# A change to a kernel

A Trainium2 kernel in Tile for eight cores. Each change is traced through the code before it is run; then its result is given, and at the end why.

## The inputs

From the reference program:

~~~python
D_MODEL = 2048
BATCH = 1
SEQ = 512
DEPTH = 1
CHUNK = 64
N_META = 16
QB = 128
N_BUCKETS = 32
MAX_DISTANCE = 128
A_HEADS = 8
A_HEAD_DIM = 128
KV_RANK = 256
IDX_HEADS = 16
IDX_DIM = 64
TOPK_MAX = 256
B_HEADS = 8
B_QK_DIM = 64
B_V_DIM = 128
A_WIDTH = A_HEADS * A_HEAD_DIM
B_WIDTH = B_HEADS * B_V_DIM
IN_SIZES = (A_WIDTH, KV_RANK, A_WIDTH, IDX_HEADS * IDX_DIM, IDX_DIM, IDX_HEADS,
            2 * B_HEADS * B_QK_DIM, 2 * B_HEADS * B_QK_DIM, B_WIDTH, B_WIDTH,
            D_MODEL, D_MODEL)
IN_WIDTH = (3 * A_WIDTH + KV_RANK + IDX_HEADS * IDX_DIM + IDX_DIM + IDX_HEADS
            - A_WIDTH + 4 * B_HEADS * B_QK_DIM + 2 * B_WIDTH + 2 * D_MODEL)
EPS = 1e-6
kernel_name = "chunk_causal_dsa_diffattn_gated_hybrid"
_drawn_inputs = setup_float32
def setup_float32(seed: int = 0) -> dict:
    key = jax.random.key(0)
    ks = jax.random.split(key, 18)
    f32 = jnp.float32
    nrm = lambda k, shape, s: jax.random.normal(k, shape, f32) * s
    L = DEPTH
    return {
        "x": nrm(ks[0], (BATCH, SEQ, D_MODEL), 1.0),
        "meta_tokens": nrm(ks[1], (N_META, D_MODEL), 1.0),
        "rel_bias": nrm(ks[2], (N_BUCKETS, A_HEADS + B_HEADS), 0.5),
        "pre_norm_w": 1.0 + nrm(ks[3], (L, D_MODEL), 0.02),
        "w_in": nrm(ks[4], (L, D_MODEL, IN_WIDTH), D_MODEL ** -0.5),
        "kv_norm_w": 1.0 + nrm(ks[5], (L, KV_RANK), 0.02),
        "w_uk": nrm(ks[6], (L, KV_RANK, A_HEADS, A_HEAD_DIM), KV_RANK ** -0.5),
        "w_uv": nrm(ks[7], (L, KV_RANK, A_HEADS, A_HEAD_DIM), KV_RANK ** -0.5),
        "idx_k_norm_w": 1.0 + nrm(ks[8], (L, IDX_DIM), 0.02),
        "idx_k_norm_b": nrm(ks[9], (L, IDX_DIM), 0.02),
        "diff_lambda": nrm(ks[10], (L, 4, B_QK_DIM), 0.1),
        "diff_subln_w": 1.0 + nrm(ks[11], (L, B_V_DIM), 0.02),
        "w_o_a": nrm(ks[12], (L, A_WIDTH, D_MODEL), A_WIDTH ** -0.5),
        "w_o_b": nrm(ks[13], (L, B_WIDTH, D_MODEL), B_WIDTH ** -0.5),
        "w_out": nrm(ks[14], (L, D_MODEL, D_MODEL), D_MODEL ** -0.5),
        "post_norm_w": 1.0 + nrm(ks[15], (L, D_MODEL), 0.02),
    }
def setup_float32(seed=0):
    import zlib
    import numpy as np
    out = dict(_drawn_inputs(seed))
    spreads = {}
    factors = {'kv_norm_w': 8.0,
     'idx_k_norm_w': 4.185,
     'idx_k_norm_b': 4.735,
     'diff_subln_w': 3.893,
     'post_norm_w': 3.881}
    for name, (base, spread) in spreads.items():
        noise = np.random.default_rng([zlib.crc32(name.encode()), seed]).standard_normal(out[name].shape)
        drawn = base * np.exp(spread * noise) if base else spread * noise
        out[name] = __import__('jax').numpy.asarray(drawn.astype(out[name].dtype))
    for name, factor in factors.items():
        out[name] = (out[name] * factor).astype(out[name].dtype)
    return out
def setup_inputs():
    return {k: jnp.asarray(v).astype(jnp.bfloat16) for k, v in setup_float32(0).items()}
~~~

## The kernel

This version passes the check below.

~~~python
import math
import numpy as np
import ml_dtypes
import concourse.bass as bass
from concourse import mybir
from concourse.replica_groups import PhysicalAddress, get_dma_mask_from_physical, logical_to_physical_core_id
BF = mybir.dt.bfloat16
F16 = mybir.dt.float16
F32 = mybir.dt.float32
ACT = mybir.ActivationFunctionType
OP = mybir.AluOpType
GROUP = [list(range(8))]
EPS = 1e-6
NEG = -1e30
T = 528
MAX8 = (("core_a", "core_b", "hbm"))
def input_shard_spec():
    return {
        "x": (None, MAX8, None),
        "w_uk": (None, None, MAX8, None),
        "w_uv": (None, None, MAX8, None),
        "w_o_a": (None, None, MAX8),
        "w_o_b": (None, None, MAX8),
        "w_out": (None, None, MAX8),
        "post_norm_w": (None, MAX8),
    }
def _onehot():
    rel = np.arange(-527, 129)
    n = np.abs(rel)
    large = 8 + np.floor(np.log(np.maximum(n, 1) / 8.0) / math.log(16.0) * 8 + 1e-9).astype(int)
    b = np.where(rel > 0, 16, 0) + np.where(n < 8, n, np.minimum(large, 15))
    oh = np.zeros((32, 656), np.float32)
    oh[b, np.arange(656)] = 1.0
    return oh.astype(ml_dtypes.bfloat16)
def _rankmask():
    m = np.zeros((8, T), np.float32)
    for c in range(8):
        m[c, 80 + 64 * c:] = NEG
    return m
def kernel(tc, ins, outs):
    with tc.sbuf_pool(name="sb", bufs=1) as sb, tc.psum_pool(name="ps", bufs=1) as ps, tc.manual_schedule():
        _body(tc, ins, outs, sb, ps)
def _body(tc, ins, outs, sb, ps):
    nc = tc.nc
    x = ins["x"]
    w_in = ins["w_in"]
    ds = bass.ds
    pe, act, dve, pool = nc.tensor, nc.scalar, nc.vector, nc.gpsimd
    c_ident = nc.inline_tensor(np.eye(128, dtype=np.float32), "c_ident")
    c_onehot = nc.inline_tensor(_onehot(), "c_onehot")
    c_rmask = nc.inline_tensor(_rankmask(), "c_rmask")
    fd = nc.dram_tensor("fd", [128, 656], BF)
    fd2 = nc.dram_tensor("fd2", [128, 656], BF)
    def mm_ps(dt=F32):
        return ps.tile([128, 512 if dt == F32 else 1024], dt, tag="mm", bufs=3, name="mmps")
    def s_ps(dt=F32):
        return ps.tile([128, 1024], dt, tag="s", bufs=2, name="sps")
    def po_ps():
        return ps.tile([128, 512], F32, tag="po", bufs=1, name="pops")
    def rsq(dst, src, n, p0, p1, w=1):
        dve.tensor_scalar(dst, src, 1.0 / n, EPS, OP.mult, OP.add)
        pool.tensor_tensor(dst, dst, mhalf[p0:p1, 0:w], OP.pow)
    kto = sb.tile([128, 2, 64], F16, tag="w1", bufs=4, name="kto")
    kto2 = sb.tile([128, 2, 64], F16, name="kto2")
    own = sb.tile([80, 2048], BF, tag="t4", bufs=1, name="own")
    nc.sync.dma_start(out=own[0:64, :], in_=x[0])
    nc.sync.dma_start(out=own[64:80, :], in_=ins["meta_tokens"][:, :])
    idf = sb.tile([128, 128], F32, name="idf")
    act.dma_start(out=idf[:], in_=c_ident[:, :])
    gin = sb.tile([16, 128], BF, name="gin")
    act.dma_start(out=gin[:], in_=ins["pre_norm_w"][0].rearrange("(k p) -> k p", p=128))
    wr = w_in[0].rearrange("(k p) c -> p k c", p=128)
    w_ck = sb.tile([128, 16, 256], BF, tag="wo", bufs=1, name="w_ck")
    nc.sync.dma_start(out=w_ck[:], in_=wr[:, :, 1024:1280])
    w_iq = []
    for c in range(4):
        w = sb.tile([128, 4, 1104], BF, tag="w2", bufs=4, name="w_iq")
        nc.sync.dma_start(out=w[:], in_=wr[:, 4 * c:4 * c + 4, 2304:3408])
        w_iq.append(w)
        if c == 1:
            pid = nc.sync.partition_id()
            rbc = sb.tile([32, 2], BF, name="rbc")
            nc.sync.dma_start(out=rbc[:, 0:1], in_=ins["rel_bias"][:, ds(pid, 1)])
            nc.sync.dma_start(out=rbc[:, 1:2], in_=ins["rel_bias"][:, ds(pid + 8, 1)])
            oneh = sb.tile([32, 656], BF, name="oneh")
            nc.sync.dma_start(out=oneh[:], in_=c_onehot[:, :])
    def win_cols(base, width):
        return w_in[0, :, ds(base + pid * width, width)].rearrange("(k p) c -> p k c", p=128)
    def w1(base, nm):
        w = sb.tile([128, 16, 128], BF, tag="w1", bufs=4, name=nm)
        nc.sync.dma_start(out=w[:], in_=win_cols(base, 128))
        return w
    def w2(src, nm):
        w = sb.tile([128, 16, 256], BF, tag="w2", bufs=4, name=nm)
        nc.sync.dma_start(out=w[:], in_=src)
        return w
    w_kb = w1(4432, "w_kb")
    w_vb = sb.tile([128, 16, 128], BF, tag="w1", bufs=4, name="w_vb")
    w_zb = sb.tile([128, 16, 128], BF, tag="w1", bufs=4, name="w_zb")
    rmask = sb.tile([64, T], F32, name="rmask")
    nc.sync.dma_start(out=rmask[:], in_=c_rmask[ds(pid, 1), :].broadcast_to([64, T]))
    scr = sb.tile([128, 8], F32, name="scr")
    dve.memset(scr[:], 0.0)
    act.activation(scr[:, 0:4], scr[:, 4:8], ACT.Exp)
    kvw = sb.tile([80, 256], BF, name="kvw")
    act.dma_start(out=kvw[:], in_=ins["kv_norm_w"][0].partition_broadcast(80))
    iknw = sb.tile([80, 64], BF, name="iknw")
    act.dma_start(out=iknw[:], in_=ins["idx_k_norm_w"][0].partition_broadcast(80))
    iknb = sb.tile([80, 64], BF, name="iknb")
    act.dma_start(out=iknb[:], in_=ins["idx_k_norm_b"][0].partition_broadcast(80))
    zeros = sb.tile([128, 512], F16, name="zeros")
    dve.memset(zeros[:], 0.0)
    onesf = sb.tile([80, 128], F32, name="onesf")
    dve.memset(onesf[:], 1.0)
    mhalf = sb.tile([128, 8], F32, name="mhalf")
    dve.memset(mhalf[:], -0.5)
    idb = sb.tile([128, 128], BF, name="idb")
    idh = sb.tile([128, 128], F16, name="idh")
    gT = sb.tile([128, 16], F32, name="gT")
    uT = sb.tile([128, 16, T], F16, tag="big", bufs=1, name="uT")
    uhl = sb.tile([128, 16, 2, 80], F16, name="uhl")
    hr64 = sb.tile([64, 8, 256], BF, name="hr64")
    KT = sb.tile([128, 4, T], F16, name="KT")
    SMr = sb.tile([64, 8, T], BF, name="SMr")
    def warm(n):
        for i in range(n):
            pe.matmul(pw_[:], zeros[:, 0:128], zeros[:], start=True, stop=True)
    with tc.collective(replica_groups=GROUP, shared_outs=[uT[:], hr64[:], KT[:], SMr[:]], sems=5) as cc:
        sem = cc.sems
        spq = s_ps()
        spk = s_ps()
        pik = spk[:, 0:512]
        pw_ = po_ps()
        for g in range(2):
            pe.matmul(spq[:, 512 * g:512 * g + 512], zeros[:, 0:128], zeros[:], start=True, stop=False, skip_group_check=True)
        warm(5)
        dve.tensor_copy(idb[:], idf[:])
        pg = mm_ps(BF)
        pe.transpose(pg[:, 0:16], gin[:], idb[0:16, 0:16])
        dve.tensor_copy(gT[:], pg[:, 0:16])
        sqa = sb.tile([80, 1056], BF, tag="L", bufs=4, name="sqa")
        sqb = sb.tile([80, 992], BF, tag="L", bufs=4, name="sqb")
        st_own = sb.tile([80, 2], F32, name="st_own")
        act.activation(sqa[:], own[:, 0:1056], ACT.Square, accum_out=st_own[:, 0:1])
        dve.tensor_tensor_reduce(sqb[:], own[:, 1056:2048], own[:, 1056:2048], 1.0, 0.0, OP.mult, OP.add, st_own[:, 1:2])
        tmpf = sb.tile([128, 4, 320], F32, tag="t5", bufs=1, name="tmpf")
        tv = [tmpf[:, c, :].rearrange("p (k f) -> p k f", k=4) for c in range(4)]
        def t1(c):
            p = mm_ps(BF)
            for k in range(4):
                pe.transpose(p[:, 80 * k:80 * k + 80], own[:, 128 * (4 * c + k):128 * (4 * c + k) + 128], idb[0:80, 0:80])
            dve.tensor_tensor(tv[c], p[:, 0:320].rearrange("p (k f) -> p k f", k=4),
                              gT[:, 4 * c:4 * c + 4].unsqueeze(2).broadcast_to([128, 4, 80]), OP.mult)
        dve.tensor_tensor(st_own[:, 0:1], st_own[:, 0:1], st_own[:, 1:2], OP.add)
        rsq(st_own[:, 0:1], st_own[:, 0:1], 2048, 0, 80)
        t1(0)
        t1(1)
        diag = sb.tile([80, 80], F32, name="diag")
        dve.tensor_scalar(diag[:], idf[0:80, 0:80], st_own[:, 0:1], None, OP.mult)
        warm(3)
        pr = mm_ps()
        pe.matmul(pr[:, 0:80], onesf[:], diag[:], start=True, stop=True)
        t1(2)
        Rb = sb.tile([128, 80], F32, name="Rb")
        dve.tensor_copy(Rb[:], pr[:, 0:80])
        warm(2)
        def t2(c):
            dve.tensor_tensor(tv[c], tv[c], Rb[:].unsqueeze(1).broadcast_to([128, 4, 80]), OP.mult)
            act.copy(uhl[:, 4 * c:4 * c + 4, 0, :], tv[c])
        t2(0)
        t1(3)
        for c in range(1, 4):
            t2(c)
        for c in range(4):
            dve.tensor_tensor(uhl[:, 4 * c:4 * c + 4, 1, :], tv[c], uhl[:, 4 * c:4 * c + 4, 0, :], OP.subtract)
        dve.tensor_copy(idh[:], idf[:])
        act.copy(uT[:, :, 0:16], uhl[:, :, 0, 64:80])
        for h in range(2):
            inc = cc.remote_dma_broadcast_einops(uT[:, 8 * h:8 * h + 8, 16:T], uhl[:, 8 * h:8 * h + 8, 0, 0:64],
                                                 remote_sem=sem[0], repeat="R p k c -> S p k (R c)")
        cc.wait_inc(sem[0], 2 * inc, acquire=[uT[:, :, 16:T]])
        pck = mm_ps()
        for hl in range(2):
            for k in range(16):
                pe.matmul(pck[0:80, 0:256], uhl[:, k, hl, :], w_ck[:, k, :], start=hl + k == 0, stop=hl + k == 16)
        st_c = sb.tile([80, 1], F32, name="st_c")
        jk = sb.tile([80, 256], F32, name="jk")
        act.activation(jk[:], pck[0:80, 0:256], ACT.Square, accum_out=st_c[:])
        rsq(st_c[:], st_c[:], 256, 0, 80)
        pk = sb.tile([80, 4, 128], F16, name="pk")
        dve.scalar_tensor_tensor(pk[:, 2:4, :].rearrange("p a b -> p (a b)"), pck[0:80, 0:256], st_c[:, 0:1], kvw[:], OP.mult, OP.mult)
        def send_keys(f0, i, src):
            p = mm_ps(F16)
            for f in range(2):
                pe.transpose(p[:, 80 * f:80 * f + 80], pk[:, f0 + f, :], idh[0:80, 0:80])
            pv = p[:, 0:160].rearrange("p (f c) -> p f c", f=2)
            dve.tensor_copy(src[:], pv[:, :, 0:64])
            act.copy(KT[:, f0:f0 + 2, 0:16], pv[:, :, 64:80])
            inc = cc.remote_dma_broadcast_einops(KT[:, f0:f0 + 2, 16:T], src[:], remote_sem=sem[i], repeat="R p f c -> S p f (R c)")
            cc.wait_inc(sem[i], inc, acquire=[KT[:, f0:f0 + 2, 16:T]])
        for c in range(4):
            for k in range(4):
                for hl in range(2):
                    pe.matmul(pik[0:80, 0:80], uhl[:, 4 * c + k, hl, :], w_iq[c][:, k, 1024:1104], start=c + k + hl == 0, stop=c + k + hl == 7)
            for R in range(8):
                for k in range(4):
                    pe.matmul(spq[:, 128 * R:128 * R + 128], w_iq[c][:, k, 128 * R:128 * R + 128],
                              uhl[:, 4 * c + k, :, 0:64], start=False, stop=c + k == 6, skip_group_check=True)
        iw2 = sb.tile([128, 8], F32, name="iw2")
        iwb = sb.tile([64, 8], F32, name="iwb")
        iwv = pik[0:64, 64:80].rearrange("p (j e h) -> p j e h", j=4, e=2)
        dve.tensor_copy(iw2[0:64, :].rearrange("p (j h) -> p j h", j=4), iwv[:, :, 0, :])
        mu = sb.tile([80, 2], F32, name="mu")
        ikc = sb.tile([80, 64], F32, name="ikc")
        dve.tensor_scalar(ikc[:], pik[0:80, 0:64], -1.0 / 64, None, OP.mult, OP.add, accum_out=mu[:, 0:1])
        dve.tensor_copy(iwb[:].rearrange("p (j h) -> p j h", j=4), iwv[:, :, 1, :])
        pi = mm_ps()
        pe.matmul(pi[64:128, 0:8], idf[0:64, 0:64], iwb[:], start=True, stop=True)
        dve.tensor_scalar(ikc[:], pik[0:80, 0:64], mu[:, 0:1], None, OP.add)
        act.activation(jk[:, 0:64], ikc[:], ACT.Square, accum_out=mu[:, 1:2])
        rsq(mu[:, 1:2], mu[:, 1:2], 64, 0, 80)
        dve.scalar_tensor_tensor(ikc[:], ikc[:], mu[:, 1:2], iknw[:], OP.mult, OP.mult)
        dve.tensor_tensor(ikc[:], ikc[:], iknb[:], OP.add)
        dve.tensor_copy(pk[:, 0, 0:64], ikc[:])
        dve.tensor_copy(pk[:, 0, 64:128], ikc[:])
        for e in range(2):
            dve.tensor_tensor(pk[:, 1, 64 * e:64 * e + 64], ikc[:], pk[:, 0, 0:64], OP.subtract)
        act.copy(iw2[64:128, :], pi[64:128, 0:8])
        rb2 = sb.tile([32, 2, 128], BF, name="rb2")
        dve.tensor_copy(rb2[:], rbc[:].unsqueeze(2).broadcast_to([32, 2, 128]))
        F = []
        for i, dr in ((1, fd), (0, fd2)):
            fsb = sb.tile([128, 656], BF, tag="fsb", bufs=2, name="fsb")
            for c0, c1 in ((0, 512), (512, 656)):
                pf = mm_ps()
                pe.matmul(pf[:, 0:c1 - c0], rb2[:, i, :], oneh[:, c0:c1], start=True, stop=True)
                act.copy(fsb[:, c0:c1], pf[:, 0:c1 - c0])
            nc.sync.dma_start(out=dr[:, :], in_=fsb[:])
            Ft = sb.tile([128, T], BF, name="F%d" % i)
            F.append(Ft)
        FB, FA = F
        send_keys(0, 2, kto)
        send_keys(2, 3, kto2)
        inc = cc.remote_dma_broadcast_einops(hr64[:], own[0:64, :].rearrange("p (s c) -> p s c", s=8),
                                             remote_sem=sem[1], rearrange="R p S c -> S p R c")
        cc.wait_inc(sem[1], inc, acquire=[hr64[:]])
        iqr = sb.tile([128, 8, 2, 64], F16, name="iqr")
        for g in range(2):
            pq = spq[:, 512 * g:512 * g + 512].rearrange("p (r h q) -> p r h q", r=4, h=2)
            iql = sb.tile([128, 4, 64], F32, tag="iql", bufs=2, name="iql")
            act.copy(iql[:], pq[:, :, 1, :])
            dve.tensor_tensor(iql[:], pq[:, :, 0, :], iql[:], OP.add)
            act.copy(iqr[:, 4 * g:4 * g + 4, 0, :], iql[:])
            dve.tensor_tensor(iqr[:, 4 * g:4 * g + 4, 1, :], iql[:], iqr[:, 4 * g:4 * g + 4, 0, :], OP.subtract)
        w_qb = sb.tile([128, 16, 128], BF, tag="w1", bufs=4, name="w_qb")
        nc.sync.dma_start(out=w_qb[:], in_=win_cols(3408, 128))
        nc.sync.dma_start(out=FB[:], in_=bass.AP(tensor=fd, offset=127, ap=[[655, 128], [1, T]]))
        nc.sync.dma_start(out=FA[:], in_=bass.AP(tensor=fd2, offset=127, ap=[[655, 128], [1, T]]))
        nc.sync.dma_start(out=w_vb[:], in_=win_cols(5456, 128))
        nc.sync.dma_start(out=w_zb[:], in_=win_cols(6480, 128))
        lp = sb.tile([128, 4, 64], BF, name="lp")
        nc.sync.dma_start(out=lp[:], in_=ins["diff_lambda"][0].partition_broadcast(128))
        slw = sb.tile([128, 128], BF, name="slw")
        nc.sync.dma_start(out=slw[:], in_=ins["diff_subln_w"][0].partition_broadcast(128))
        wuk = sb.tile([128, 2, 128], BF, name="wuk")
        nc.sync.dma_start(out=wuk[:], in_=ins["w_uk"][0, :, 0, :].rearrange("(k p) c -> p k c", p=128))
        wuv = sb.tile([128, 2, 128], BF, name="wuv")
        nc.sync.dma_start(out=wuv[:], in_=ins["w_uv"][0, :, 0, :].rearrange("(k p) c -> p k c", p=128))
        w_qa = w1(0, "w_qa")
        w_gb = w2(win_cols(9552, 256), "w_gb")
        w_za = w1(1280, "w_za")
        w_ga = w2(win_cols(7504, 256), "w_ga")
        w_o = sb.tile([128, 16, 256], BF, tag="w2", bufs=4, name="w_o")
        nc.sync.dma_start(out=w_o[:, 0:8, :], in_=ins["w_o_b"][0].rearrange("(k p) c -> p k c", p=128))
        nc.sync.dma_start(out=w_o[:, 8:16, :], in_=ins["w_o_a"][0].rearrange("(k p) c -> p k c", p=128))
        w_ou = w2(ins["w_out"][0].rearrange("(k p) c -> p k c", p=128), "w_ou")
        pw = sb.tile([128, 256], BF, name="pw")
        nc.sync.dma_start(out=pw[:], in_=ins["post_norm_w"][0].partition_broadcast(128))
        hres = sb.tile([128, 4, 256], BF, name="hres")
        for e in range(2):
            nc.sync.dma_start(out=hres[64 * e:64 * e + 64, :, :], in_=hr64[:].rearrange("p (t e) c -> p t e c", e=2)[:, :, e, :])
        qb = sb.tile([128, 512], F16, name="qb")
        kb = sb.tile([128, T], F16, name="kb")
        vb = sb.tile([128, 5, 128], F16, name="vb")
        qa = sb.tile([128, 512], F16, name="qa")
        ka = sb.tile([128, T], F16, name="ka")
        va = sb.tile([128, 5, 128], F16, name="va")
        szb = sb.tile([128, 4, 128], F16, name="szb")
        sza = sb.tile([128, 4, 128], F16, name="sza")
        sgb = sb.tile([128, 2, 512], F16, name="sgb")
        sga = sb.tile([128, 2, 512], F16, name="sga")
        later = []
        def colmm(w, done):
            p = mm_ps()
            for q in range(4):
                for k in range(4 * q, 4 * q + 4):
                    pe.matmul(p[:], w[:, k, :], uT[:, k, 16:T], start=k == 0, stop=k == 15)
                if q == 3:
                    done(p)
                yield
        def tokmm(w, done):
            p = mm_ps()
            for s in range(4):
                for k in range(16):
                    pe.matmul(p[:, 128 * s:128 * s + 128], uT[:, k, 16 + 128 * s:144 + 128 * s], w[:, k, :], start=k == 0, stop=k == 15)
                if s == 3:
                    done(p)
                yield
        def scaled(dst, sc_):
            return lambda p: act.activation(dst, p[:], ACT.Copy, scale=sc_)
        def meta_mm(fn, dst, M):
            p = mm_ps()
            for k in range(16):
                fn(p, k)
            act.copy(dst, p[0:M, 0:16] if M == 128 else p[0:16, 0:128])
        def silu2(sz):
            def done(p):
                th = sb.tile([128, 512], F16, tag="th", bufs=2, name="th")
                szf = sz[:].rearrange("p t d -> p (t d)")
                act.activation(th[:], p[:], ACT.Tanh, scale=0.5)
                act.copy(szf, p[:])
                later.append(lambda: dve.scalar_tensor_tensor(szf, th[:], 1.0, szf, OP.add, OP.mult))
            return done
        def sig(g, m):
            def done(p):
                act.activation(g[:, m, :], p[:], ACT.Tanh, scale=0.5)
                later.append(lambda: dve.tensor_scalar(g[:, m, :], g[:, m, :], 0.5, 0.5, OP.mult, OP.add))
            return done
        def flush():
            for fn in later:
                fn()
            later.clear()
        def kvA():
            p = s_ps()
            for n in range(2):
                for k in range(2):
                    pe.matmul(p[:, 512 * n:512 * n + 264], wuk[:, k, :], KT[:, 2 + k, 264 * n:264 * n + 264], start=k == 0, stop=k == 1)
            act.copy(ka[:].rearrange("p (n f) -> p n f", n=2), p[:].rearrange("p (n f) -> p n f", n=2)[:, :, 0:264])
            p = mm_ps()
            p0 = mm_ps()
            for k in range(2):
                pe.matmul(p0[0:16, 0:128], KT[:, 2 + k, 0:16], wuv[:, k, :], start=k == 0, stop=k == 1)
            for s in range(4):
                for k in range(2):
                    pe.matmul(p[:, 128 * s:128 * s + 128], KT[:, 2 + k, 16 + 128 * s:144 + 128 * s], wuv[:, k, :], start=k == 0, stop=k == 1)
            act.activation(va[:, 1:5, :].rearrange("p a b -> p (a b)"), p[:], ACT.Copy, scale=0.5)
            act.activation(va[0:16, 0, :], p0[0:16, 0:128], ACT.Copy, scale=0.5)
        def chain():
            yield from colmm(w_kb, lambda p: act.copy(kb[:, 16:T], p[:]))
            meta_mm(lambda p, k: pe.matmul(p[:, 0:16], w_kb[:, k, :], uT[:, k, 0:16], start=k == 0, stop=k == 15), kb[:, 0:16], 128)
            yield
            yield from colmm(w_qb, scaled(qb[:], 0.125))
            yield from tokmm(w_vb, lambda p: act.copy(vb[:, 1:5, :].rearrange("p a b -> p (a b)"), p[:]))
            meta_mm(lambda p, k: pe.matmul(p[0:16, 0:128], uT[:, k, 0:16], w_vb[:, k, :], start=k == 0, stop=k == 15), vb[0:16, 0, :], 16)
            yield
            yield from tokmm(w_zb, silu2(szb))
            yield from colmm(w_qa, scaled(qa[:], 128.0 ** -0.5))
            yield from tokmm(w_za, silu2(sza))
            yield from colmm(w_gb[:, :, 0:128], sig(sgb, 0))
            yield from colmm(w_gb[:, :, 128:256], sig(sgb, 1))
            yield from colmm(w_ga[:, :, 0:128], sig(sga, 0))
            yield from colmm(w_ga[:, :, 128:256], sig(sga, 1))
        it = chain()
        def f(n):
            for _ in range(n):
                next(it, None)
        acc = sb.tile([128, T], F32, name="acc")
        for j in range(4):
            sp = [s_ps(), s_ps()]
            for hp in range(2):
                for n in range(2):
                    for a, b in ((0, 0), (1, 0), (0, 1)):
                        for e in range(2):
                            pe.matmul(sp[hp][64 * e:64 * e + 64, 512 * n:512 * n + 264],
                                      iqr[64 * hp:64 * hp + 64, 2 * j + e, a, :],
                                      KT[64 * hp:64 * hp + 64, b, 264 * n:264 * n + 264],
                                      start=(a, b) == (0, 0), stop=(a, b) == (0, 1), skip_group_check=True)
            for hp in range(2):
                rl = sb.tile([128, T], F32, tag="L", bufs=4, name="rl")
                act.activation(rl[:].rearrange("p (n f) -> p n f", n=2),
                               sp[hp][:].rearrange("p (n f) -> p n f", n=2)[:, :, 0:264], ACT.Relu)
                h = 2 * j + hp
                if h == 0:
                    dve.tensor_scalar(acc[:], rl[:], iw2[:, 0:1], None, OP.mult)
                else:
                    dve.scalar_tensor_tensor(acc[:], rl[:], iw2[:, h:h + 1], acc[:], OP.mult, OP.add)
            f((0, 1, 1, 1)[j])
        fold = sb.tile([128, 64], F32, name="fold")
        dve.tensor_tensor(fold[:], idf[:, 0:64], idf[:, 64:128], OP.add)
        dve.memset(FB[0:64, 464:528], NEG)
        f(2)
        pfold = s_ps()
        for n in range(2):
            pe.matmul(pfold[0:64, 512 * n:512 * n + 264], fold[:], acc[:, 264 * n:264 * n + 264], start=True, stop=True)
        sc = sb.tile([64, T], F32, name="sc")
        stk = sb.tile([64, 8], F32, name="stk")
        pfv = pfold[0:64, :].rearrange("p (n f) -> p n f", n=2)[:, :, 0:264]
        scv = sc[:].rearrange("p (n f) -> p n f", n=2)
        dve.tensor_scalar(scv, pfv, 1.0, None, OP.mult, OP.min, accum_out=stk[:, 0:1])
        dve.tensor_tensor_reduce(sc[:], sc[:], rmask[:], 1.0, -3e38, OP.add, OP.max, stk[:, 1:2])
        dve.tensor_tensor(stk[:, 2:3], stk[:, 1:2], stk[:, 0:1], OP.subtract)
        dve.tensor_scalar(stk[:, 2:3], stk[:, 2:3], 1e-20, None, OP.max)
        dve.reciprocal(stk[:, 2:3], stk[:, 2:3])
        dve.tensor_scalar(sc[:], sc[:], stk[:, 0:1], stk[:, 2:3], OP.subtract, OP.mult)
        NST = 18
        tt = stk[:, 3:4]
        cnt = stk[:, 4:5]
        dve.memset(tt, 0.5)
        scj = sb.tile([64, T], BF, name="scj")
        state = [0]
        def count():
            dve.tensor_scalar(scj[:], sc[:], tt, None, OP.is_ge, OP.add, accum_out=cnt)
        def step(n=1):
            for _ in range(n):
                i = state[0]
                if i >= NST:
                    return
                st = 2.0 ** -(i + 2)
                dve.tensor_scalar(cnt, cnt, 131.5, 2 * st, OP.is_ge, OP.mult)
                dve.scalar_tensor_tensor(tt, cnt, -st, tt, OP.add, OP.add)
                if i < NST - 1:
                    count()
                state[0] = i + 1
        count()
        def pieces(t):
            w = 144 + 128 * t
            return [(0, w)] if w <= 512 else [(0, 264), (264, 264)]
        def soft(sps, t, Fs):
            w = 144 + 128 * t
            st = sb.tile([128, 4], F32, tag="smst", bufs=6, name="smst")
            L = sb.tile([128, T], F32, tag="L", bufs=4, name="L")
            f0 = 384 - 128 * t
            if w <= 512:
                o, i0, i1 = L[:, 0:w], sps[:, 0:w], Fs[:, f0:f0 + w]
            else:
                o = L[:].rearrange("p (n f) -> p n f", n=2)
                i0 = sps[:].rearrange("p (n f) -> p n f", n=2)[:, :, 0:264]
                i1 = Fs[:].rearrange("p (n f) -> p n f", n=2)
            dve.tensor_tensor_reduce(o, i0, i1, -1.0, 3e38, OP.add, OP.min, st[:, 0:1])
            P = sb.tile([128, T], F16, tag="P", bufs=4, name="P")
            act.activation(P[:, 0:w], L[:, 0:w], ACT.Exp, bias=st[:, 0:1], scale=-1.0, accum_out=st[:, 1:2])
            return P, st
        def pt_mm(P, t):
            pt = mm_ps(F16)
            pe.transpose(pt[0:16, 0:128], P[:, 0:16], idh[:])
            for s in range(t + 1):
                pe.transpose(pt[:, 128 + 128 * s:256 + 128 * s], P[:, 16 + 128 * s:144 + 128 * s], idh[:])
            PT = sb.tile([128, 640], F16, tag="PT", bufs=3, name="PT")
            act.copy(PT[0:16, 0:128], pt[0:16, 0:128])
            act.copy(PT[:, 128:256 + 128 * t], pt[:, 128:256 + 128 * t])
            return PT
        def pv_mm(PT, t, V, po):
            for s in range(-1, t + 1):
                kp = 16 if s < 0 else 128
                pe.matmul(po[:, 128 * t:128 * t + 128], PT[0:kp, 128 + 128 * s:256 + 128 * s], V[0:kp, s + 1, :],
                          start=s < 0, stop=s == t, skip_group_check=True)
        def b_scores(t):
            sps = [s_ps(), s_ps()]
            for n, (c0, cw) in enumerate(pieces(t)):
                for i in range(2):
                    pe.matmul(sps[i][:, 512 * n:512 * n + cw], qb[64 * i:64 * i + 64, 128 * t:128 * t + 128], kb[64 * i:64 * i + 64, c0:c0 + cw],
                              start=True, stop=True)
            return sps
        pob = po_ps()
        f(4)
        sps = b_scores(0)
        step()
        lj = sb.tile([128, 64], F32, name="lj")
        ls = sb.tile([128, 4], F32, name="ls")
        dve.tensor_tensor_reduce(lj[:], lp[:, 0, :], lp[:, 1, :], 1.0, 0.0, OP.mult, OP.add, ls[:, 0:1])
        dve.tensor_tensor_reduce(lj[:], lp[:, 2, :], lp[:, 3, :], 1.0, 0.0, OP.mult, OP.add, ls[:, 1:2])
        act.activation(ls[:, 2:4], ls[:, 0:2], ACT.Exp)
        nlam = sb.tile([128, 1], F32, name="nlam")
        dve.tensor_tensor(nlam[:], ls[:, 3:4], ls[:, 2:3], OP.subtract)
        dve.tensor_scalar(nlam[:], nlam[:], -0.2, None, OP.add)
        rB = sb.tile([128, 4], F32, name="rB")
        f(3)
        for t in range(4):
            w = 144 + 128 * t
            step()
            P1, s1 = soft(sps[0], t, FB)
            step()
            P2, s2 = soft(sps[1], t, FB)
            step()
            f(1)
            if t < 3:
                sps = b_scores(t + 1)
            dve.reciprocal(s2[:, 2:3], s2[:, 1:2])
            dve.reciprocal(rB[:, t:t + 1], s1[:, 1:2])
            dve.scalar_tensor_tensor(s2[:, 3:4], s2[:, 2:3], s1[:, 1:2], nlam[:], OP.mult, OP.mult)
            step()
            dve.scalar_tensor_tensor(P1[:, 0:w], P2[:, 0:w], s2[:, 3:4], P1[:, 0:w], OP.mult, OP.add)
            f(2)
            PT = pt_mm(P1, t)
            f(2)
            pv_mm(PT, t, vb, pob)
            if t < 3:
                flush()
        step(NST)
        dve.tensor_scalar(tt, tt, -(2.0 ** -(NST + 1)), None, OP.add)
        SM = sb.tile([64, T], BF, name="SM")
        dve.tensor_scalar(SM[:], sc[:], tt, NEG, OP.is_lt, OP.mult)
        inc = cc.remote_dma_broadcast_einops(SMr[:], SM[:], remote_sem=sem[4], repeat="R p f -> S p R f")
        cc.wait_inc(sem[4], inc, acquire=[SMr[:]])
    gbr = sb.tile([128, 8, 512], BF, name="gbr")
    gar_t = sb.tile([128, 2, 8, 256], BF, tag="wo", bufs=1, name="gar")
    gar = [gar_t[:, h, :, :] for h in range(2)]
    mixr = [sb.tile([128, 16, 256], BF, name="mixr%d" % h) for h in range(2)]
    gated = [sb.tile([128, 512], BF, name="gated%d" % i) for i in range(2)]
    gT_ = [sb.tile([128, 512], BF, name="gT%d" % i) for i in range(2)]
    def gate_T(i, t0, t1):
        p = mm_ps(BF)
        for t in range(t0, t1):
            pe.transpose(p[:, 128 * t:128 * t + 128], gated[i][:, 128 * t:128 * t + 128], idb[:])
        act.copy(gT_[i][:, 128 * t0:128 * t1], p[:, 128 * t0:128 * t1])
    sto = [sb.tile([128, 1], F32, name="sto%d" % t) for t in range(4)]
    str_ = [sb.tile([128, 8, 1], F32, name="str%d" % t) for t in range(4)]
    finr = [sb.tile([128, 2048], BF, tag="w1", bufs=4, name="finr") for t in range(4)]
    with tc.collective(replica_groups=GROUP, shared_outs=[gbr[:], gar_t[:], mixr[0][:], mixr[1][:]] + [a[:] for a in str_ + finr], sems=13) as cc:
        sem = cc.sems
        def a_scores(t):
            sp = s_ps()
            for n, (c0, cw) in enumerate(pieces(t)):
                pe.matmul(sp[:, 512 * n:512 * n + cw], qa[:, 128 * t:128 * t + 128], ka[:, c0:c0 + cw], start=True, stop=False, skip_group_check=True)
                for e in range(2):
                    pe.matmul(sp[64 * e:64 * e + 64, 512 * n:512 * n + cw], idb[0:64, 0:64], SMr[:, 2 * t + e, c0:c0 + cw],
                              start=False, stop=e == 1, skip_group_check=True)
            P, st = soft(sp, t, FA)
            dve.reciprocal(st[:, 2:3], st[:, 1:2])
            return P, st
        kvA()
        sq4 = sb.tile([128, 4], F32, name="sq4")
        oj = sb.tile([128, 512], BF, name="oj")
        for t in range(4):
            act.activation(oj[:, 128 * t:128 * t + 128], pob[:, 128 * t:128 * t + 128], ACT.Square, accum_out=sq4[:, t:t + 1])
        rB2 = sb.tile([128, 4], F32, name="rB2")
        dve.tensor_tensor(rB2[:], rB[:], rB[:], OP.mult)
        dve.tensor_tensor(sq4[:], sq4[:], rB2[:], OP.mult)
        rsq(sq4[:], sq4[:], 128, 0, 128, 4)
        dve.tensor_tensor(sq4[:], sq4[:], rB[:], OP.mult)
        flush()
        szw = sb.tile([128, 4, 128], F16, name="szw")
        dve.tensor_tensor(szw[:], szb[:], slw[:].unsqueeze(1).broadcast_to([128, 4, 128]), OP.mult)
        dve.tensor_scalar(szw[:], szw[:], 0.4, None, OP.mult)
        for t in range(4):
            dve.scalar_tensor_tensor(gated[0][:, 128 * t:128 * t + 128], pob[:, 128 * t:128 * t + 128], sq4[:, t:t + 1], szw[:, t, :], OP.mult, OP.mult)
        f(3)
        A0 = a_scores(0)
        A1 = a_scores(1)
        gate_T(0, 0, 4)
        inc = cc.remote_dma_broadcast_einops(gbr[:], gT_[0][:], remote_sem=sem[0], repeat="R p f -> S p R f")
        cc.wait_inc(sem[0], inc, acquire=[gbr[:]])
        poa = po_ps()
        def a_gate(t, st):
            dve.scalar_tensor_tensor(gated[1][:, 128 * t:128 * t + 128], poa[:, 128 * t:128 * t + 128], st[:, 2:3], sza[:, t, :], OP.mult, OP.mult)
        def a_send(h):
            gate_T(1, 2 * h, 2 * h + 2)
            inc = cc.remote_dma_broadcast_einops(gar[h], gT_[1][:, 256 * h:256 * h + 256], remote_sem=sem[1 + h], repeat="R p f -> S p R f")
            cc.wait_inc(sem[1 + h], inc, acquire=[gar[h]])
        mb = sb.tile([128, 2, 512], F32, tag="t5", bufs=1, name="mb")
        def y_b(m):
            p = mm_ps()
            for k in range(8):
                pe.matmul(p[:], w_o[:, k, 128 * m:128 * m + 128], gbr[:, k, :], start=k == 0, stop=k == 7)
            dve.tensor_tensor(mb[:, m, :], p[:], sgb[:, m, :], OP.mult)
        mix = [sb.tile([128, 2, 256], BF, name="mix%d" % h) for h in range(2)]
        def y_a(h):
            c = slice(256 * h, 256 * h + 256)
            for m in range(2):
                p = mm_ps()
                for k in range(8):
                    pe.matmul(p[:, 0:256], w_o[:, 8 + k, 128 * m:128 * m + 128], gar[h][:, k, :], start=k == 0, stop=k == 7)
                ma = sb.tile([128, 256], F32, tag="ma", bufs=2, name="ma")
                dve.tensor_tensor(ma[:], p[:, 0:256], sga[:, m, c], OP.mult)
                dve.tensor_tensor(mix[h][:, m, :], mb[:, m, c], ma[:], OP.add)
            inc = cc.remote_dma_broadcast_einops(mixr[h][:], mix[h][:], remote_sem=sem[3 + h], repeat="R p m c -> S p (R m) c")
            cc.wait_inc(sem[3 + h], inc, acquire=[mixr[h][:]])
        f(1)
        PT0 = pt_mm(A0[0], 0)
        f(1)
        pv_mm(PT0, 0, va, poa)
        a_gate(0, A0[1])
        A2 = a_scores(2)
        PT1 = pt_mm(A1[0], 1)
        f(1)
        pv_mm(PT1, 1, va, poa)
        a_gate(1, A1[1])
        A3 = a_scores(3)
        PT2 = pt_mm(A2[0], 2)
        f(1)
        a_send(0)
        pv_mm(PT2, 2, va, poa)
        a_gate(2, A2[1])
        PT3 = pt_mm(A3[0], 3)
        f(4)
        pv_mm(PT3, 3, va, poa)
        a_gate(3, A3[1])
        flush()
        y_b(0)
        a_send(1)
        flush()
        f(100)
        flush()
        y_b(1)
        y_a(0)
        y_a(1)
        osb = sb.tile([128, 4, 256], F32, tag="t4", bufs=1, name="osb")
        rso = sb.tile([128, 4], F32, name="rso")
        def out_mm(t):
            p = mm_ps()
            for k in range(16):
                pe.matmul(p[:, 0:256], mixr[t // 2][:, k, 128 * (t % 2):128 * (t % 2) + 128], w_ou[:, k, :], start=k == 0, stop=k == 15)
            j = sb.tile([128, 256], F32, tag="oj2", bufs=2, name="oj2")
            act.activation(j[:], p[:, 0:256], ACT.Square, accum_out=sto[t][:])
            dve.tensor_tensor(osb[:, t, :], p[:, 0:256], pw[:], OP.mult)
            inc = cc.remote_dma_broadcast_einops(str_[t][:], sto[t][:], remote_sem=sem[5 + t], repeat="R p f -> S p R f")
            cc.wait_inc(sem[5 + t], inc, acquire=[str_[t][:]])
        def to_rank0(t):
            for arm in tc.SwitchCoreId([mybir.EngineType.Pool, mybir.EngineType.SP], n=256):
                rank = arm.logical % 8
                base = arm.logical - rank
                root = logical_to_physical_core_id(base, arm.node_id_4)
                me = logical_to_physical_core_id(arm.logical, arm.node_id_4)
                if rank == 0:
                    n = sum(bin(get_dma_mask_from_physical(logical_to_physical_core_id(base + q, arm.node_id_4), root)).count("1") for q in range(1, 8))
                    cc.wait_inc(sem[9 + t], n, acquire=[finr[t][:]])
                    nc.sync.dma_start(out=outs[0][0, 128 * t:128 * t + 128, :], in_=finr[t][:])
                else:
                    pa = PhysicalAddress.from_phys(root, node_id=arm.node_id_4)
                    cc.remote_dma(finr[t][:, 256 * rank:256 * rank + 256], finr[t][:, 0:256], remote_sem=sem[9 + t],
                                  pid=pa.pnc, routing_id=pa.rid, dma_engine_mask=get_dma_mask_from_physical(me, root))
        def finish(t):
            dve.tensor_reduce(rso[:, t:t + 1], str_[t][:].rearrange("p r f -> p f r"), mybir.AxisListType.X, OP.add)
            rsq(rso[:, t:t + 1], rso[:, t:t + 1], 2048, 0, 128)
            dve.scalar_tensor_tensor(finr[t][:, 0:256], osb[:, t, :], rso[:, t:t + 1], hres[:, t, :], OP.mult, OP.add)
            to_rank0(t)
        out_mm(0)
        out_mm(1)
        finish(0)
        out_mm(2)
        finish(1)
        out_mm(3)
        finish(2)
        finish(3)
~~~

## The check

Each version is built for the chip and then run in the instruction-level simulator with its race detector on. The run must end, and the outputs must be finite and agree with the reference within bounds. A version can fail by a data race, a semaphore race, a deadlock, NaN or inf, wrong values, a read of memory that it has not written, or a refusal by the build. The simulator fills memory that was never written with NaN and refuses most reads of bytes that still belong to an earlier tile. Tile gives a tile its slot at its first write; tiles of one tag take their slots in the order in which the code first writes them, while other ready work may be reordered; a deadlock over slots is found when the kernel is built.

## Change 1, to the kernel above

~~~diff
--- before.py
+++ after.py
@@ -71,7 +71,6 @@
     act.dma_start(out=gin[:], in_=ins["pre_norm_w"][0].rearrange("(k p) -> k p", p=128))
     wr = w_in[0].rearrange("(k p) c -> p k c", p=128)
     w_ck = sb.tile([128, 16, 256], BF, tag="wo", bufs=1, name="w_ck")
-    nc.sync.dma_start(out=w_ck[:], in_=wr[:, :, 1024:1280])
     w_iq = []
     for c in range(4):
         w = sb.tile([128, 4, 1104], BF, tag="w2", bufs=4, name="w_iq")
@@ -179,16 +178,7 @@
             inc = cc.remote_dma_broadcast_einops(uT[:, 8 * h:8 * h + 8, 16:T], uhl[:, 8 * h:8 * h + 8, 0, 0:64],
                                                  remote_sem=sem[0], repeat="R p k c -> S p k (R c)")
         cc.wait_inc(sem[0], 2 * inc, acquire=[uT[:, :, 16:T]])
-        pck = mm_ps()
-        for hl in range(2):
-            for k in range(16):
-                pe.matmul(pck[0:80, 0:256], uhl[:, k, hl, :], w_ck[:, k, :], start=hl + k == 0, stop=hl + k == 16)
-        st_c = sb.tile([80, 1], F32, name="st_c")
-        jk = sb.tile([80, 256], F32, name="jk")
-        act.activation(jk[:], pck[0:80, 0:256], ACT.Square, accum_out=st_c[:])
-        rsq(st_c[:], st_c[:], 256, 0, 80)
         pk = sb.tile([80, 4, 128], F16, name="pk")
-        dve.scalar_tensor_tensor(pk[:, 2:4, :].rearrange("p a b -> p (a b)"), pck[0:80, 0:256], st_c[:, 0:1], kvw[:], OP.mult, OP.mult)
         def send_keys(f0, i, src):
             p = mm_ps(F16)
             for f in range(2):
@@ -210,6 +200,7 @@
         iwb = sb.tile([64, 8], F32, name="iwb")
         iwv = pik[0:64, 64:80].rearrange("p (j e h) -> p j e h", j=4, e=2)
         dve.tensor_copy(iw2[0:64, :].rearrange("p (j h) -> p j h", j=4), iwv[:, :, 0, :])
+        jk = sb.tile([80, 256], F32, name="jk")
         mu = sb.tile([80, 2], F32, name="mu")
         ikc = sb.tile([80, 64], F32, name="ikc")
         dve.tensor_scalar(ikc[:], pik[0:80, 0:64], -1.0 / 64, None, OP.mult, OP.add, accum_out=mu[:, 0:1])
@@ -240,10 +231,6 @@
             F.append(Ft)
         FB, FA = F
         send_keys(0, 2, kto)
-        send_keys(2, 3, kto2)
-        inc = cc.remote_dma_broadcast_einops(hr64[:], own[0:64, :].rearrange("p (s c) -> p s c", s=8),
-                                             remote_sem=sem[1], rearrange="R p S c -> S p R c")
-        cc.wait_inc(sem[1], inc, acquire=[hr64[:]])
         iqr = sb.tile([128, 8, 2, 64], F16, name="iqr")
         for g in range(2):
             pq = spq[:, 512 * g:512 * g + 512].rearrange("p (r h q) -> p r h q", r=4, h=2)
@@ -253,6 +240,7 @@
             act.copy(iqr[:, 4 * g:4 * g + 4, 0, :], iql[:])
             dve.tensor_tensor(iqr[:, 4 * g:4 * g + 4, 1, :], iql[:], iqr[:, 4 * g:4 * g + 4, 0, :], OP.subtract)
         w_qb = sb.tile([128, 16, 128], BF, tag="w1", bufs=4, name="w_qb")
+        nc.sync.dma_start(out=w_ck[:], in_=wr[:, :, 1024:1280])
         nc.sync.dma_start(out=w_qb[:], in_=win_cols(3408, 128))
         nc.sync.dma_start(out=FB[:], in_=bass.AP(tensor=fd, offset=127, ap=[[655, 128], [1, T]]))
         nc.sync.dma_start(out=FA[:], in_=bass.AP(tensor=fd2, offset=127, ap=[[655, 128], [1, T]]))
@@ -290,6 +278,7 @@
         sgb = sb.tile([128, 2, 512], F16, name="sgb")
         sga = sb.tile([128, 2, 512], F16, name="sga")
         later = []
+        due = []
         def colmm(w, done):
             p = mm_ps()
             for q in range(4):
@@ -326,9 +315,11 @@
                 act.activation(g[:, m, :], p[:], ACT.Tanh, scale=0.5)
                 later.append(lambda: dve.tensor_scalar(g[:, m, :], g[:, m, :], 0.5, 0.5, OP.mult, OP.add))
             return done
-        def flush():
-            for fn in later:
+        def flush(everything=False):
+            due.extend(later if everything else [])
+            for fn in due:
                 fn()
+            due[:] = [] if everything else later
             later.clear()
         def kvA():
             p = s_ps()
@@ -345,11 +336,30 @@
                     pe.matmul(p[:, 128 * s:128 * s + 128], KT[:, 2 + k, 16 + 128 * s:144 + 128 * s], wuv[:, k, :], start=k == 0, stop=k == 1)
             act.activation(va[:, 1:5, :].rearrange("p a b -> p (a b)"), p[:], ACT.Copy, scale=0.5)
             act.activation(va[0:16, 0, :], p0[0:16, 0:128], ACT.Copy, scale=0.5)
+        pk_c = []
+        def ckv():
+            p = mm_ps()
+            for hl in range(2):
+                for k in range(16):
+                    pe.matmul(p[0:80, 0:256], uhl[:, k, hl, :], w_ck[:, k, :], start=hl + k == 0, stop=hl + k == 16)
+                    if k == 7:
+                        yield
+                if hl:
+                    st_c = sb.tile([80, 1], F32, name="st_c")
+                    act.activation(jk[:], p[0:80, 0:256], ACT.Square, accum_out=st_c[:])
+                    pk_c.append((p, st_c))
+                yield
+        def ckv_norm():
+            p, st_c = pk_c[0]
+            rsq(st_c[:], st_c[:], 256, 0, 80)
+            step()
+            dve.scalar_tensor_tensor(pk[:, 2:4, :].rearrange("p a b -> p (a b)"), p[0:80, 0:256], st_c[:, 0:1], kvw[:], OP.mult, OP.mult)
         def chain():
             yield from colmm(w_kb, lambda p: act.copy(kb[:, 16:T], p[:]))
             meta_mm(lambda p, k: pe.matmul(p[:, 0:16], w_kb[:, k, :], uT[:, k, 0:16], start=k == 0, stop=k == 15), kb[:, 0:16], 128)
             yield
             yield from colmm(w_qb, scaled(qb[:], 0.125))
+            yield from ckv()
             yield from tokmm(w_vb, lambda p: act.copy(vb[:, 1:5, :].rearrange("p a b -> p (a b)"), p[:]))
             meta_mm(lambda p, k: pe.matmul(p[0:16, 0:128], uT[:, k, 0:16], w_vb[:, k, :], start=k == 0, stop=k == 15), vb[0:16, 0, :], 16)
             yield
@@ -474,7 +484,9 @@
         dve.tensor_tensor(nlam[:], ls[:, 3:4], ls[:, 2:3], OP.subtract)
         dve.tensor_scalar(nlam[:], nlam[:], -0.2, None, OP.add)
         rB = sb.tile([128, 4], F32, name="rB")
-        f(3)
+        f(5)
+        step()
+        ckv_norm()
         for t in range(4):
             w = 144 + 128 * t
             step()
@@ -485,17 +497,21 @@
             f(1)
             if t < 3:
                 sps = b_scores(t + 1)
+            if t == 0:
+                send_keys(2, 3, kto2)
+                inc = cc.remote_dma_broadcast_einops(hr64[:], own[0:64, :].rearrange("p (s c) -> p s c", s=8),
+                                                     remote_sem=sem[1], rearrange="R p S c -> S p R c")
+                cc.wait_inc(sem[1], inc, acquire=[hr64[:]])
             dve.reciprocal(s2[:, 2:3], s2[:, 1:2])
             dve.reciprocal(rB[:, t:t + 1], s1[:, 1:2])
             dve.scalar_tensor_tensor(s2[:, 3:4], s2[:, 2:3], s1[:, 1:2], nlam[:], OP.mult, OP.mult)
             step()
             dve.scalar_tensor_tensor(P1[:, 0:w], P2[:, 0:w], s2[:, 3:4], P1[:, 0:w], OP.mult, OP.add)
-            f(2)
+            f(2 if t < 3 else 4)
             PT = pt_mm(P1, t)
             f(2)
             pv_mm(PT, t, vb, pob)
-            if t < 3:
-                flush()
+            flush()
         step(NST)
         dve.tensor_scalar(tt, tt, -(2.0 ** -(NST + 1)), None, OP.add)
         SM = sb.tile([64, T], BF, name="SM")
@@ -538,7 +554,7 @@
         dve.tensor_tensor(sq4[:], sq4[:], rB2[:], OP.mult)
         rsq(sq4[:], sq4[:], 128, 0, 128, 4)
         dve.tensor_tensor(sq4[:], sq4[:], rB[:], OP.mult)
-        flush()
+        flush(True)
         szw = sb.tile([128, 4, 128], F16, name="szw")
         dve.tensor_tensor(szw[:], szb[:], slw[:].unsqueeze(1).broadcast_to([128, 4, 128]), OP.mult)
         dve.tensor_scalar(szw[:], szw[:], 0.4, None, OP.mult)
@@ -558,11 +574,13 @@
             inc = cc.remote_dma_broadcast_einops(gar[h], gT_[1][:, 256 * h:256 * h + 256], remote_sem=sem[1 + h], repeat="R p f -> S p R f")
             cc.wait_inc(sem[1 + h], inc, acquire=[gar[h]])
         mb = sb.tile([128, 2, 512], F32, tag="t5", bufs=1, name="mb")
-        def y_b(m):
-            p = mm_ps()
-            for k in range(8):
-                pe.matmul(p[:], w_o[:, k, 128 * m:128 * m + 128], gbr[:, k, :], start=k == 0, stop=k == 7)
-            dve.tensor_tensor(mb[:, m, :], p[:], sgb[:, m, :], OP.mult)
+        def y_b(h):
+            c = slice(256 * h, 256 * h + 256)
+            for m in range(2):
+                p = mm_ps()
+                for k in range(8):
+                    pe.matmul(p[:, 0:256], w_o[:, k, 128 * m:128 * m + 128], gbr[:, k, c], start=k == 0, stop=k == 7)
+                dve.tensor_tensor(mb[:, m, c], p[:, 0:256], sgb[:, m, c], OP.mult)
         mix = [sb.tile([128, 2, 256], BF, name="mix%d" % h) for h in range(2)]
         def y_a(h):
             c = slice(256 * h, 256 * h + 256)
@@ -595,14 +613,14 @@
         f(4)
         pv_mm(PT3, 3, va, poa)
         a_gate(3, A3[1])
-        flush()
+        flush(True)
+        f(1)
+        a_send(1)
+        f(100)
+        flush(True)
         y_b(0)
-        a_send(1)
-        flush()
-        f(100)
-        flush()
+        y_a(0)
         y_b(1)
-        y_a(0)
         y_a(1)
         osb = sb.tile([128, 4, 256], F32, tag="t4", bufs=1, name="osb")
         rso = sb.tile([128, 4], F32, name="rso")
~~~

### Trace

1. Hunks in order.
 - The early `w_ck` load (tag "wo", bufs=1) is dropped.
 - The `pck` matmuls, `st_c`, `jk` and the write of `pk[:, 2:4, :]` leave the start of the first collective; `jk` is now created before `mu`.
 - `send_keys(2, 3, kto2)` (sem[3]) and the `hr64` broadcast with its `cc.wait_inc(sem[1], ...)` leave their place after `send_keys(0, 2, kto)`.
 - The `w_ck` load reappears on the sync queue before `w_qb`.
 - `flush` gains a one-call delay through `due`.
 - `ckv` (4 yields, one "mm" PSUM tile) enters the chain after `w_qb`; `ckv_norm` is added.
 - `f(3)` becomes `f(5)`, then `step()` and `ckv_norm()`.
 - At `t == 0` the key send and the `hr64` broadcast are issued after `b_scores(1)`. The last trip uses `f(4)`, and every trip flushes.
 - In the second collective, flushes become `flush(True)`, `y_b` is split by column half, and `a_send(1)` moves before `y_b(0)`.

2. Chain units. The order is now kb 1-4, its meta 5, qb 6-9, ckv 10-13, vb 14-17, its meta 18, zb 19-22, qa 23-26, za 27-30, gb 31-34 and 35-38, ga 39-42 and 43-46. The scoring loop runs 0+1+1+1 = 3, `f(2)` reaches 5, and `f(4)` reaches 9. So `qb` is complete before `b_scores(0)`. `f(5)` reaches 14, which passes unit 13, where `pk_c.append((p, st_c))` runs. Is `pk_c[0]` filled when `ckv_norm` reads it? Yes. `step` is defined before the call, and `jk` exists by then.

3. `ckv` arithmetic. Start is at `hl + k == 0` only. `hl + k == 16` is true only at (1, 15), since hl = 0 stops at 15. The group is one accumulation into 80 x 256 fp32, 1 KiB of one 2 KiB bank. It holds its own "mm" tile while open, so `first_mm` from another group cannot clear its bits; the Trainium skill's PSUM page makes that clearing per bank and quadrant. `jk[:]` is rewritten by the engine that wrote `jk[:, 0:64]` and nobody reads it. Closed.

4. "mm" slots, bufs=3. Is there a point with four live tiles? The ckv tile lives from unit 10 to `ckv_norm`, and only vb's tile (unit 14) joins it. At t = 0, `f(1)` reaches 15 with vb open, `send_keys` takes a second tile, and the ckv tile is already read in program order. `f(2)` reaches 17, finishing vb, before `pt_mm`. After the loop the count is 14+5+5+5+7 = 36, so gb's second half (35-38) is open while `kvA` takes `p` and `p0`: three live, exactly the limit. In the second collective `f(3)` reaches 39. The ga tile 39-42 is then joined by `gate_T` and `PT0`, each evacuated by an ACT copy written right after, so a free slot returns before `PT1`. No fourth live tile.

5. vb before use. At t = 0 the units are 15, 17, then 19 before `pv_mm(PT, 0, vb, pob)`. Units 17 and 18 write `vb[:, 1:5, :]` and `vb[0:16, 0, :]`. Closed.

6. `flush`. zb's closure is appended at unit 22 in t = 1, moves to `due` at the end of t = 1, and runs at the end of t = 2. za (30) and the first sgb (34) land in `due` at t = 3 and run in `flush(True)` before `szw`. `due[:] = ... later` copies the list before `later.clear()`, so nothing is lost. The remaining gates close at 38, 42 and 46. The count after `f(4)` exhausts the chain, and `flush(True)` follows before `y_b(0)`. `th` has two tiles for two slots. Closed.

7. `w_ck` and `wo`. The load is written before `ckv`'s matmuls, and `gar_t` is not needed until the second collective, after those reads. `uhl` has its own tag. `own` (tag "t4") now lives until the broadcast at t = 0, and `osb` is first written in `out_mm(0)`, much later. Closed.

8. Latent keys. `pk[:, 2:4, :]` is written in `ckv_norm`, before `send_keys(2, 3, kto2)`. `KT[:, 2:4, :]` is first read by `kvA`, after `cc.wait_inc(sem[3], ...)`. The indexer matmuls read only `KT[..., b, ...]` with b in 0, 1, so peers' late writes do not overlap them. Closed.

9. `hr64`. Removed at the early position are three things together: the broadcast into `hr64[:]`, its increment on sem[1], and `cc.wait_inc(sem[1], inc, acquire=[hr64[:]])`. Which reader relied on that wait? The unchanged lines after the `pw` load:
 `nc.sync.dma_start(out=hres[64 * e:64 * e + 64, :, :], in_=hr64[:].rearrange(...)[:, :, e, :])`
 No hunk touches them. They stand before the chain is even defined, while the new broadcast stands inside `for t in range(4)`, at t == 0. In the code's order `hres` is copied from `hr64` before anything writes `hr64`: its only other mention is in `shared_outs`, and the only filler is the broadcast.

10. Could the sync queue be held long enough for the data to arrive anyway? Tag "w1" first writes are w_kb, kto, w_qb, w_vb, w_zb, w_qa, w_za over four slots. w_zb can take kto's slot, w_qa that of w_kb (after unit 5), and w_za that of w_qb (after unit 9). "w2" slots come back when the `w_iq` matmuls end, before the scoring loop. So the queue can reach the `hres` copies shortly after unit 9. The broadcast of `own` is written after unit 15, two `soft` calls and `b_scores(1)`. The Trainium skill's DMA page says an issuing engine performs its waits before dispatch, and only the full completion count shows that data landed. No such wait on sem[1] precedes these copies now, because the acquire is later in the code.

11. Does dependency tracking repair it? Tracking follows code order, so the copy is a read that precedes the acquire. The later acquire is ordered behind the read, and the read is never held for the peers' writes. The copy takes [64, 4, 256] per e from bytes no one has written. `hres` is then added in `finish` on the way to `finr`, so bytes copied too early would also reach the output. The peers' later writes into `hr64` have no order with this core's copies either, which makes a race report a second possible face of the same fault.

12. `y_b(h)`. `gbr[:, k, c]` is [128, 256], output `p[:, 0:256]` is 1 KiB of a bank, and `mb[:, m, c]` is written for both m before `y_a(h)` reads the same `c`. `a_send(1)` needs `gated[1]` for t = 2 and 3, both written. Closed.

13. Weighing. The moves of `ckv`, `flush`, `y_b` and the key send hold up. The `hr64` broadcast and wait moved without their reader: the `hres` copies stay in front. That is fixed by code order and met on the schedule that step 10 gives. The first symptom should be the read of never-written `hr64`. An unordered-access report against the peers' remote writes is next in likelihood, and NaN in the output after that.

Verdict before the run: it reads memory that it has not written, or goes out of bounds (chance of passing: 4 in 100).

### Result

The version read memory that it had not written, or went out of bounds.

~~~text
concourse.bass_interp.WorkerFailure: Worker process crashed during simulation: 1 (exit code 1), 2 (exit code 1), 3 (exit code 1), 4 (exit code 1), 5 (exit code 1), 6 (exit code 1), 7 (exit code 1), 8 (exit code 1)
Worker 1 raised RuntimeError: Attempt to read data for sbuf tensor hr64_153 (id: 34) accessed memory that's uninitialized
(The other workers' errors are in this exception's `raised`, and on stderr.)
~~~

## Trying a fix

Steps 9 to 11 found it: `hr64_153` is the `hr64` whose broadcast and wait on sem[1] moved behind the two `hres` copies. Worker 1 reads it unwritten; all eight crashed, the others' texts being cut. The copies have to follow that wait, inside `if t == 0`.

~~~diff
--- before.py
+++ after.py
@@ -266,6 +266,4 @@
         nc.sync.dma_start(out=pw[:], in_=ins["post_norm_w"][0].partition_broadcast(128))
         hres = sb.tile([128, 4, 256], BF, name="hres")
-        for e in range(2):
-            nc.sync.dma_start(out=hres[64 * e:64 * e + 64, :, :], in_=hr64[:].rearrange("p (t e) c -> p t e c", e=2)[:, :, e, :])
         qb = sb.tile([128, 512], F16, name="qb")
         kb = sb.tile([128, T], F16, name="kb")
@@ -503,4 +501,6 @@
                                                      remote_sem=sem[1], rearrange="R p S c -> S p R c")
                 cc.wait_inc(sem[1], inc, acquire=[hr64[:]])
+                for e in range(2):
+                    nc.sync.dma_start(out=hres[64 * e:64 * e + 64, :, :], in_=hr64[:].rearrange("p (t e) c -> p t e c", e=2)[:, :, e, :])
             dve.reciprocal(s2[:, 2:3], s2[:, 1:2])
             dve.reciprocal(rB[:, t:t + 1], s1[:, 1:2])
~~~

Both copies now follow the acquire, so they wait for all 16 counts of sem[1], and `hres` is first read in `finish`. Every weight load stands ahead of them on the sync queue and only the output stores come later, so the wait blocks nothing the broadcast needs. No tile or space is added. The remaining risk is a fault hidden in the moved `ckv`, `flush` or PSUM tiles, whose counts hold on recounting. Chance of passing: 88 in 100.

The patched version passed the check.

The run confirms the cure: the copies follow the acquire and the check passes, though the patched version was not run on a chip. The cause's "inside `if t == 0`" is one choice, not a need: any place after that wait and before `finish(0)` reads `hres` would do, for instance after the loop. The patch gives up the copies' early issue but no move of the change. One run tested both hunks together.

## Why change 1 failed

By the tools' settled behaviour, `cc.wait_inc` executes nothing by default. This core's later reads and writes of the acquired buffer wait for the count; its earlier ones do not. Before the change the acquire stood ahead of the `hres` copies in code order, and that protected them.

A chip would be harmed too (not run). The early copies carry no wait for the peers, and the Trainium skill's DMA page makes the full semaphore count the sign that data has landed. They can copy old bytes into the residual that `finish` adds to the output.

The trace in hindsight. Step 9 decided it, by asking which reader relied on the removed `wait_inc`; step 11 rightly said that a later acquire does not hold an earlier read. Both hold. Recounted: `f` reaches 9, 14, then 19, 24, 29 and 36; `kvA` makes three live "mm" tiles; each copy is [64, 4, 256]. The result settles step 10's question, since the copies did run ahead of the data. No run shows the race that step 11 names as a second face. The patched version orders the copies behind the counted increments, which removes that face as well. It keeps the change's other moves and passes with them.

To carry over. When a broadcast and its `cc.wait_inc(..., acquire=[...])` are moved later, list every reader of the acquired buffer and check that each one that needs the peers' data still follows the wait in code order, since earlier reads are not held.
